# A change to a kernel

A Trainium2 kernel in raw Bass. Each change is traced through the code before it is run; then its result is given, and at the end why.

## The inputs

From the reference program:

~~~python
D_MODEL = 1024
BATCH = 1
SEQ = 1024
DEPTH = 1
N_META = 16
WINDOW = 128
BLOCK = 128
PREFIX = BLOCK
PAD_FRONT = PREFIX - N_META
ATT_HEADS = 8
ATT_KV_HEADS = 2
ATT_HEAD_DIM = 64
ATT_GROUP = ATT_HEADS // ATT_KV_HEADS
ATT_Q = ATT_HEADS * ATT_HEAD_DIM
ATT_KV = ATT_KV_HEADS * ATT_HEAD_DIM
DN_HEADS = 4
DN_HEAD_DIM = 128
DN_W = DN_HEADS * DN_HEAD_DIM
DN_CHUNK = 64
CONV_WIDTH = 4
D_FF = -(-8 * D_MODEL // (3 * 256)) * 256
RMS_EPS = 1e-6
IN_SIZES = (ATT_Q, ATT_KV, ATT_KV, DN_W, DN_W, DN_W, DN_W, DN_HEADS, DN_HEADS, D_MODEL, D_MODEL)
IN_WIDTH = ATT_Q + 2 * ATT_KV + 4 * DN_W + 2 * DN_HEADS + 2 * D_MODEL
kernel_name = "hybrid_swa_sink_gated_deltanet_parallel"
_drawn_inputs = setup_inputs
def setup_inputs(seed: int = 0) -> dict:
    key = jax.random.key(seed)
    ks = jax.random.split(key, 20)
    f32 = jnp.float32
    nrm = lambda k, shape, scale: jax.random.normal(k, shape, f32) * scale
    gain = lambda k, shape: 1.0 + 0.02 * jax.random.normal(k, shape, f32)
    dt = jnp.exp(jax.random.uniform(ks[5], (DEPTH, DN_HEADS), f32, jnp.log(1e-3), jnp.log(1e-1)))
    return {
        "x": nrm(ks[0], (BATCH, SEQ, D_MODEL), 1.0),
        "meta_tokens": nrm(ks[1], (N_META, D_MODEL), 1.0),
        "w_in": nrm(ks[2], (DEPTH, D_MODEL, IN_WIDTH), D_MODEL ** -0.5),
        "b_in": nrm(ks[3], (DEPTH, IN_WIDTH), 0.02),
        "conv_w": nrm(ks[4], (DEPTH, CONV_WIDTH, 3 * DN_W), CONV_WIDTH ** -0.5),
        "a_log": jnp.log(jax.random.uniform(ks[6], (DEPTH, DN_HEADS), f32, 1.0, 16.0)),
        "dt_bias": dt + jnp.log(-jnp.expm1(-dt)),
        "dn_norm_w": gain(ks[7], (DEPTH, DN_HEAD_DIM)),
        "att_sinks": nrm(ks[8], (DEPTH, ATT_HEADS), 1.0),
        "w_att_out": nrm(ks[9], (DEPTH, ATT_Q, D_MODEL), ATT_Q ** -0.5),
        "w_dn_out": nrm(ks[10], (DEPTH, DN_W, D_MODEL), DN_W ** -0.5),
        "w_out": nrm(ks[11], (DEPTH, D_MODEL, D_MODEL), D_MODEL ** -0.5),
        "norm_mix_pre": gain(ks[12], (DEPTH, D_MODEL)),
        "norm_mix_post": gain(ks[13], (DEPTH, D_MODEL)),
        "norm_ffn_pre": gain(ks[14], (DEPTH, D_MODEL)),
        "norm_ffn_post": gain(ks[15], (DEPTH, D_MODEL)),
        "w_ffn_in": nrm(ks[16], (DEPTH, D_MODEL, 2 * D_FF), D_MODEL ** -0.5),
        "w_ffn_out": nrm(ks[17], (DEPTH, D_FF, D_MODEL), D_FF ** -0.5),
    }
def setup_inputs(seed=0):
    import zlib
    import numpy as np
    out = dict(_drawn_inputs(seed))
    spreads = {}
    factors = {'dn_norm_w': 3.496,
     'att_sinks': 8.0,
     'norm_mix_post': 3.344,
     'norm_ffn_pre': 3.471,
     'norm_ffn_post': 4.973}
    for name, (base, spread) in spreads.items():
        noise = np.random.default_rng([zlib.crc32(name.encode()), seed]).standard_normal(out[name].shape)
        drawn = base * np.exp(spread * noise) if base else spread * noise
        out[name] = __import__('jax').numpy.asarray(drawn.astype(out[name].dtype))
    for name, factor in factors.items():
        out[name] = (out[name] * factor).astype(out[name].dtype)
    return out
~~~

## The kernel

This version passes the check below. Parts that the changes do not touch are left out, as marked.

~~~python
import concourse.bass as bass
from concourse import mybir
import numpy as np
F32 = mybir.dt.float32
F32R = mybir.dt.float32r
ACT = mybir.ActivationFunctionType
ALU = mybir.AluOpType
AX = mybir.AxisListType
P = 128
D = 1024
KT = D // P
TOK = 1024
NT = TOK // P
META = 16
LW = META + TOK
HALF = 512
FF = 2816
EPS = 1e-6
NEG = -1.0e30
DH = 4
HD = 64
GRP = 4
# ... lines 23 to 25 left out
R_BIAS, R_BG, R_PRE, R_POST, R_FPRE, R_FPOST, R_DNW, R_CONV = 0, 22, 38, 46, 54, 62, 70, 71
NROWS = R_CONV + 48
# ... lines 28 to 47 left out
def filled(op, c):
    lane = lane_of(op)
    if isinstance(c, int):
# ... lines 51 to 58 left out
def build(nc, x, meta, w_in, b_in, conv_w, a_log, dt_bias, dn_norm_w, att_sinks, w_att, w_dn, w_out,
# ... lines 60 to 72 left out
    def region(start, size):
        cur = [start]
        def take(name, shape, dt=F32):
            n = 4 * int(np.prod(shape[1:]))
            t = at(name, shape, dt, cur[0])
            cur[0] += (n + 31) // 32 * 32
            assert cur[0] <= start + size, (name, cur[0] - start, size)
            return t
        return take
# ... lines 82 to 84 left out
    ident = keep("ident", [P, P])
# ... lines 86 to 92 left out
    params = keep("params", [P, P])
# ... lines 94 to 100 left out
    half = keep("minus_half", [P, 1])
# ... lines 102 to 106 left out
    small = keep("small", [P, 96])
# ... lines 108 to 111 left out
    R2 = R1 + 65536
    R3 = R2 + 32768
    end = nc.sbuf_usable_end
    assert end - R3 >= 12288, (end, R3, end - R3)
    take = region(R0, R1 - R0)
    h_hi = take("h_hi", [P, KT, LW], F32R)
    h_lo = take("h_lo", [P, KT, LW], F32R)
    take = region(R1, R2 - R1)
    aq = take("att_q", [P, GRP, TOK])
    ak = take("att_k", [P, P + TOK])
    av = take("att_v", [P, P + TOK])
    vtok = take("att_v_tokens", [P, NT + 1, P])
    gz = take("dn_gate", [P, DH, TOK])
    kwin = take("k_window", [P, 2, META + 2 * P])
    qblk = take("q_block", [P, 2, GRP, P])
    vwin = [take("v_window0", [P, 2, P])]
    vmeta = take("v_meta", [META, P])
# ... lines 129 to 138 stand in the diff
    cs = take("stored", [P, 2, LW])
    take = region(R3, end - R3)
    sqc = take("qk_squares", [P, 2, LW])
    take = region(R0, R1 - R0)
    qkv = take("qkv", [P, 2, 12, P])
    names = ["X1", "X2", "X3", "X4", "X5", "X6", "X7", "X8", "En", "Ninv", "TT0", "t1", "DT", "DL", "attT0",
             "vb0", "kd0", "Z", "vn", "o1", "op", "osq", "on", "S"]
    buf = {k: take("b_" + k, [P, DH, P]) for k in names}
    vwin.append(take("v_window1", [P, 2, P]))
    where = dict(Dn="X1", B="X1", DnT="X2", BT="X2", D2="X3", D8="X3", B2="X3", D2T="X4", B2T="X4", D4="X5",
                 B4="X5", D4T="X6", M1="X7", M3="X7", W1="X7", W3="X7", M2="X8", M4="X8", W2="X8")
    for k, v in where.items():
        buf[k] = buf[v]
    take = region(R3, end - R3)
    buf.update({k: take("b_" + k, [P, DH, P]) for k in ("TT1", "attT1", "vb1", "kd1")})
    take = region(R2, R3 - R2)
    ya = take("y_att", [P, GRP, TOK])
    yd = take("y_dn", [P, DH, TOK])
    take = region(R0, R1 - R0)
    y_hi = take("y_hi", [P, KT, TOK], F32R)
    y_lo = take("y_lo", [P, KT, TOK], F32R)
    take = region(R1, R2 - R1)
    m_hi = take("m_hi", [P, KT, TOK], F32R)
    m_lo = take("m_lo", [P, KT, TOK], F32R)
    take = region(R2, R3 - R2)
    gin = take("gates_in", [P, 2, 2, TOK])
    mt = take("merge_parts", [P, 2, TOK])
    take = region(R2, R3 - R2)
    oT = take("o_T", [P, KT, TOK])
    take = region(R3, end - R3)
# ... lines 169 to 171 left out
    take = region(R0, R1 - R0)
    xtok = take("x_tokens", [P, NT, D])
    take = region(R0, R1 - R0)
    f_hi = take("f_hi", [P, KT, TOK], F32R)
    f_lo = take("f_lo", [P, KT, TOK], F32R)
    take = region(R1, R2 - R1)
    u_hi = take("u_hi", [P, KT, TOK], F32R)
    u_lo = take("u_lo", [P, KT, TOK], F32R)
    take = region(R2, R3 - R2)
    facc = take("ffn_sum", [P, KT, TOK])
    take = region(R3, end - R3)
    sg = take("silu_gate", [P, TOK])
    up = take("hidden", [P, TOK])
    take = region(R0, R1 - R0)
    x2b = take("x2_back", [P, KT, TOK])
    otile = take("out_tile", [P, 4, D])
    ps = nc.alloc_psum_tensor("ps", [P, 8, HALF], F32)
# ... lines 189 to 195 left out
    x_in = [sem("x_in0"), sem("x_in1")]
    x_sum, x_rs, x_nrm, x_tr, x_wt, x_hi, x_lo = (sem("x_sum"), sem("x_rs"), sem("x_nrm"), sem("x_tr"), sem("x_wt"),
                                                  sem("x_hi"), sem("x_lo"))
    par_in, par_tr, par_ok, wd_in, wd_h, wd_l = (sem("par_in"), sem("par_tr"), sem("par_ok"), sem("wd_in"),
                                                 sem("wd_h"), sem("wd_l"))
    consts, bc_in = sem("consts"), sem("bc_in")
# ... lines 202 to 228 left out
    TR = nc.tensor.transpose
    MM = nc.tensor.matmul
    def wait(eng, s, value):
        if isinstance(value, int) and value <= 0:
            return
        eng.wait_ge(s, value)
    def settle(eng):
        eng.wait_ge(consts, 1)
    def steps(eng, first, last, body, peel=0):
        for n in range(first, first + peel):
            body(n, n // 2, n % 2)
        s = first + peel
        if s == last:
            return
        assert (last - s) % 2 == 0
        if last - s == 2:
            for n in (s, s + 1):
                body(n, n // 2, n % 2)
            return
        with eng.Fori(0, (last - s) // 2) as i:
            for u in (0, 1):
                body(i * 2 + (s + u), i + (s + u) // 2, (s + u) % 2)
# ... lines 251 to 255 left out
    def delta_bank(op):
        return ps[:, 5 + lane_of(op), :].rearrange("p (h c) -> p h c", h=DH)
    def banks(b, n=2):
        return ps[:, b:b + n, :].rearrange("p a b -> p (a b)")
    def split_hi(n1, m1, u1):
        wait(nc.scalar, raw_in[u1], (m1 + 1) * 48)
        wait(nc.scalar, mm_done, n1 - 1)
        nc.scalar.activation(whi[:, u1], raw[:, u1], ACT.Copy).then_inc(w_hi, 1)
    def split_lo(n1, m1, u1):
        wait(nc.vector, w_hi, n1 + 1)
# ... lines 266 to 268 left out
    def dense(n, m, u, hi, lo, c0, nk=KT, meta_cols=False, ks=None, bank=0):
        if ks is None:
            wait(nc.tensor, w_lo, n + 1)
            wait(nc.tensor, evac[u], m)
            ks = list(range(nk))
        last = None
        groups = [(4 * u + bank + b, c0 + b * HALF, HALF) for b in range(2)]
        if meta_cols:
            groups.append((4 * u + 2, 0, META))
        for b, c, w in groups:
            for k in ks:
                for i, (a, mv) in enumerate(((whi, hi), (whi, lo), (wlo, hi))):
                    last = MM(ps[:, b, 0:w], a[:, u, k, :], mv[:, k, c:c + w],
                              start=(k == ks[0] and i == 0), stop=(k == ks[-1] and i == 2))
        return last
    block = nc.Block()
# ... lines 285 to 292 stand in the diff
        for dst, cnt, src in ((GRP, 18, b_in[K0:DAB0]), (R_BG, 16, b_in[G0:G0 + 2048]), (R_PRE, 8, n_pre),
                              (R_POST, 8, n_post), (R_FPRE, 8, f_pre), (R_FPOST, 8, f_post), (R_DNW, 1, dn_norm_w),
                              (R_CONV, 48, conv_w.rearrange("k c -> (k c)"))):
            sp.dma_start(prow[dst:dst + cnt, :], src.rearrange("(t p) -> t p", p=P)).then_inc(par_in, 16)
        def load(n, m, u, pieces):
            wait(sp, w_lo, n - 1)
            for dst, src in pieces:
                sp.dma_start(dst, src).then_inc(raw_in[u], 48 // len(pieces))
        def w_cols(w, c):
            return w[:, bass.ds(c, P)].rearrange("(k p) c -> p k c", p=P)
        def kv_w(n, m, u):
            load(n, m, u, [(raw[:, u], w_cols(w_in, (n - N_KV) * P + K0))])
        def q_w2(n, m, u):
            j = n - N_Q
            wait(sp, w_lo, n - 1)
            for g in range(2):
                sp.dma_start(raw[:, u, :, g * HD:(g + 1) * HD],
                             w_in[:, bass.ds(j * HD + g * GRP * HD, HD)].rearrange("(k p) c -> p k c", p=P)
                             ).then_inc(raw_in[u], 16 + 16 * g)
        def dn_w(n, m, u):
            load(n, m, u, [(raw[:, u], w_cols(w_in, (n - N_DN) * P + DN0))])
        def g_w(n, m, u):
            load(n, m, u, [(raw[:, u], w_cols(w_in, (n - N_G) * P + G0))])
        def merge_w(n, m, u):
            wait(sp, w_lo, n - 1)
            c = (n - N_MERGE) * P
            for g in range(2):
                src = w_att[g * GRP * HD:(g + 1) * GRP * HD, bass.ds(c, P)].rearrange("(j p) c -> p j c", p=HD)
                sp.dma_start(raw[g * HD:(g + 1) * HD, u, 0:4, :], src).then_inc(raw_in[u], 16)
            sp.dma_start(raw[:, u, 4:8, :], w_dn[:, bass.ds(c, P)].rearrange("(k p) c -> p k c", p=P)
# ... lines 323 to 337 stand in the diff
        dn_w(N_DN + 1, N_DN // 2, 1)
        def store_qkv(j, parity):
            sp.wait_ge(silu_ok, j + 1)
            sp.dma_start(qkv_d[bass.ds(j, 1)].rearrange("a p c -> p (a c)"), cs[:, parity, :]).then_inc(stored[parity], 16)
        def dn_step(n, m, u):
            dn_w(n, m, u)
            store_qkv(n - 2 - N_DN, u)
        steps(sp, N_DN + 2, N_DZ, dn_step)
        def dz_w(n, m, u):
            load(n, m, u, [(raw[:, u], w_cols(w_in, (n - N_DZ) * P + DZ0))])
            if n < N_DZ + 2:
# ... lines 349 to 353 left out
        def g_step(n, m, u):
            if not (isinstance(n, int) and n >= N_MERGE):
# ... lines 356 to 359 left out
            sp.dma_start(gate_d[bass.ds(n - 2 - N_G, 1)].rearrange("a p c -> p (a c)"), cs[:, u, 0:TOK]
# ... lines 361 to 368 left out
        def chunk_load(c, m, u):
            if isinstance(c, int) and c == 2:
                sp.wait_ge(full[lane_of("dS")], filled("dS", 0))
            elif not (isinstance(c, int) and c == 1):
                wait(sp, full[lane_of("P1")], filled("P1", c - 2))
            sp.dma_start(qkv[:, u], qkv_d[:, :, bass.ds((c - 1) * P + META, P)].rearrange("t p c -> p t c")
                         ).then_inc(qkv_in[u], 16)
        steps(sp, 1, NT + 1, chunk_load, peel=2)
        def gates_load(n, m, u):
            if isinstance(n, int) and n < N_MERGE + 2:
# ... lines 379 to 383 left out
            for g in range(2):
                sp.dma_start(gin[:, u, g, :], gate_d[bass.ds(j + 8 * g, 1)].rearrange("a p c -> p (a c)")
# ... lines 386 to 397 left out
        def ffn_weights(n0, s0, sz):
# ... lines 399 to 401 left out
            def out_w2(n, m, u):
                load(n, m, u, [(raw[:, u, 0:sz, :],
                                w_fo[s0 * P:(s0 + sz) * P, bass.ds((n - n0 - 2 * sz) * P, P)]
# ... lines 405 to 422 left out
        def out_store(t, m, u):
            sp.wait_ge(ot_ok, t + 1)
            sp.dma_start(out[bass.ds(t * P, P), :], otile[:, u, :]).then_inc(out_st[u], 16)
# ... lines 426 to 429 left out
    def _(pool):
        g = nc.gpsimd
        g.memset(ones[:], 1.0)
        g.memset(half[:], -0.5)
        g.memset(small[:, 4:5], 1.0 / D)
# ... lines 435 to 437 left out
        g.memset(ident[:], 0.0)
# ... lines 439 to 444 left out
        g.affine_select(out=ident[:], in_=ident[:], compare_op=ALU.not_equal, fill=1.0, base=0,
# ... lines 446 to 452 left out
        b3 = blocks16[:].rearrange("p (b c) -> p b c", c=16)
        g.affine_select(out=b3, in_=b3, compare_op=ALU.is_ge, fill=0.0, base=0,
                        pattern=[[-16, 8], [0, 16]], channel_multiplier=1)
        g.drain()
        g.affine_select(out=b3, in_=b3, compare_op=ALU.is_ge, fill=0.0, base=15,
                        pattern=[[16, 8], [0, 16]], channel_multiplier=-1)
        g.affine_select(out=band[:, META:META + P], in_=band[:, META:META + P], compare_op=ALU.is_gt, fill=NEG,
                        base=0, pattern=[[1, P]], channel_multiplier=-1)
        g.affine_select(out=band[:, META + P:], in_=band[:, META + P:], compare_op=ALU.is_ge, fill=NEG,
                        base=0, pattern=[[-1, P]], channel_multiplier=1)
        g.drain()
# ... lines 464 to 487 stand in the diff
        def qk_square(j, m, u):
            pool.wait_ge(silu_ok, j + 1)
            if not (isinstance(j, int) and j < 2):
                pool.wait_ge(qk_sum, j - 1)
            g.tensor_tensor(sqc[:, u, :], cs[:, u, :], cs[:, u, :], ALU.mult).then_inc(qk_sq, 1)
        steps(pool, 0, 2 * DH, qk_square, peel=2)
        pool.wait_ge(dz_ok, DH)
        g.tensor_scalar(gz[:], gz[:], params[:, R_DNW:R_DNW + 1], None, ALU.mult).then_inc(gz_ok, 1)
        pool.wait_ge(norm_ok, 1)
        g.tensor_tensor(rr[:], rr[:], half[:].unsqueeze(2).to_broadcast([P, NT + 1, 8]), ALU.pow)
        g.drain()
        pool.wait_ge(cols_ok, 3)
        g.tensor_tensor(cols[:, :, 16:20], cols[:, :, 40:44], rr[:, :, 4:8], ALU.mult)
        g.tensor_scalar(cols[:, :, 32:36], rr[:, :, 0:4], float(P) ** -0.5, None, ALU.mult)
        g.drain()
        g.tensor_tensor(cols[:, :, 12:16], cols[:, :, 16:20], rr[:, :, 4:8], ALU.mult)
        g.tensor_tensor(cols[:, :, 36:40], cols[:, :, 32:36], cols[:, :, 32:36], ALU.mult)
        g.drain()
        g.tensor_scalar(cols[:, :, 12:16], cols[:, :, 12:16], -1.0, None, ALU.mult)
        g.drain()
        g.tensor_tensor(cols[:, :, 28:32], cols[:, :, 12:16], cols[:, :, 20:24], ALU.mult)
        g.drain()
        OF, OE = small[:, 44:48], small[:, 48:52]
        S2, S2S = ([scols[:, s, o:o + 4] for s in range(2)] for o in (12, 16))
        def front_cols(c, u):
            g.tensor_copy(fcols[:, u, :], cols[:, bass.ds(c, 1), 0:20].rearrange("p a c -> p (a c)")
                          ).then_inc(col_ok, 1)
        def scan_cols(c, u):
            g.tensor_copy(scols[:, u, :], cols[:, bass.ds(c, 1), 20:40].rearrange("p a c -> p (a c)"))
# ... lines 517 to 520 left out
        def plus_one(dst, src, c, signal, L=P):
            pool.wait_ge(free[lane_of(src)], filled(src, c))
            g.tensor_tensor(buf[dst][0:L, :, 0:L], buf[src][0:L, :, 0:L],
                            ident[0:L, 0:L].unsqueeze(1).to_broadcast([L, DH, L]), ALU.add).then_inc(signal, 1)
        def out_norm(c, u):
            pool.wait_ge(ored_ok, c)
            g.tensor_tensor(OE, OE, S2S[u], ALU.mult)
            g.drain()
            g.tensor_scalar(OE, OE, 1.0 / P, EPS, ALU.mult, ALU.add)
            g.drain()
            g.tensor_tensor(OE, OE, half[:].to_broadcast([P, 4]), ALU.pow)
            g.drain()
            g.tensor_tensor(OF, OE, S2[u], ALU.mult)
            g.drain()
            g.tensor_tensor(buf["on"][:], buf["op"][:], OF.unsqueeze(2).to_broadcast([P, DH, P]),
                            ALU.mult).then_inc(on_ok, 1)
        def windows(c, u, first=False):
            if not first:
                pool.wait_ge(s_full, att_filled("O1", c - 2))
            g.tensor_copy(kwin[:, u, META:], ak[:, bass.ds((c - 1) * P, 2 * P)])
            g.tensor_copy(vwin[u][:], vtok[:, bass.ds(c - 1, 2), :])
            g.tensor_copy(qblk[:, u], aq[:, :, bass.ds((c - 1) * P, P)]).then_inc(win_ok, 1)
        def probs(c, i):
            pool.wait_ge(rec_ok, (c - 1) * 4 + (i + 1))
            pb = prob[:, i % 2]
            g.tensor_tensor(pb, pb, small[:, 56 + 2 * (i % 2):58 + 2 * (i % 2)].unsqueeze(2)
                            .to_broadcast([P, 2, META + 2 * P]), ALU.mult).then_inc(pr_ok, 1)
# ... lines 548 to 576 left out
        def merge_add(n, m, u):
            pool.wait_ge(evac[u], m + 1)
            wait(pool, m_l, n - N_MERGE)
            g.tensor_tensor(mt[:, 0, :], mt[:, 0, :], mt[:, 1, :], ALU.add).then_inc(mrg, 1)
        steps(pool, N_MERGE, N_OUT, merge_add, peel=2)
        def sum_squares(base, count):
            for k in range(count):
# ... lines 584 to 586 left out
                else:
                    g.drain()
                    g.tensor_tensor(acc[:], acc[:], sqt[:], ALU.add).then_inc(o_acc, 1)
        def rms_pow(r):
            pool.wait_ge(n_add, r)
            g.tensor_tensor(small[:, 0:8], small[:, 8:16], half[:].to_broadcast([P, 8]), ALU.pow).then_inc(n_pow, 1)
# ... lines 593 to 601 left out
        for sz in FF_GROUPS:
            def hidden_lo(j, m, u, done=done, n0=n0):
                pool.wait_ge(u_h, j + (done + 1))
                g.tensor_tensor(u_lo[:, bass.ds(j, 1), :].rearrange("p a c -> p (a c)"), up[:],
                                u_hi[:, bass.ds(j, 1), :].rearrange("p a c -> p (a c)").bitcast(F32),
                                ALU.subtract).then_inc(u_l, 1)
            steps(pool, 0, sz, hidden_lo)
            done += sz
            n0 += 2 * sz + KT
        sum_squares(2 * KT, KT)
        rms_pow(3)
# ... lines 613 to 629 stand in the diff
        def bias(base, j):
            return params[:, bass.ds(j + base, 1)]
        def kv_out(n, m, u):
            split_hi(*after(n, m, u))
            act.wait_ge(mm_done, n + 1)
            dst = (ak, av)[n]
            a.activation(dst[:, P:], banks(4 * u), ACT.Identity, bias=params[:, GRP + n:GRP + n + 1])
            a.activation(dst[:, P - META:P], ps[:, 4 * u + 2, 0:META], ACT.Identity,
                         bias=params[:, GRP + n:GRP + n + 1]).then_inc(evac[u], 1)
        kv_out(0, 0, 0)
        kv_out(1, 0, 1)
        def q_out(n, m, u):
            split_hi(*after(n, m, u))
            act.wait_ge(mm_done, n + 1)
            settle(act)
            a.activation(aq[:, bass.ds(n - N_Q, 1), :].rearrange("p a c -> p (a c)"), banks(4 * u), ACT.Identity,
                         bias=bias(0, n - N_Q)).then_inc(evac[u], 1)
        steps(act, N_Q, N_DN, q_out)
        def silu_conv(j, parity):
            act.wait_ge(conv_ok, j + 1)
            if not isinstance(j, int):
# ... lines 651 to 653 left out
            if not isinstance(j, int) or 2 <= j < 10:
# ... lines 655 to 659 left out
        def dn_out(n, m, u):
            split_hi(*after(n, m, u))
            j = n - N_DN
            if not (isinstance(n, int) and n == N_DN):
# ... lines 664 to 667 left out
            settle(act)
            a.activation(rawc[:, u, 3 + META:], banks(4 * u), ACT.Identity, bias=b)
            a.activation(rawc[:, u, 3:3 + META], ps[:, 4 * u + 2, 0:META], ACT.Identity, bias=b).then_inc(evac[u], 1)
        act.wait_ge(consts, 3)
        act.wait_ge(x_lo, NT + 1)
        steps(act, N_DN, N_DN + 8, dn_out, peel=4)
        steps(act, N_DN + 8, N_DZ, dn_out, peel=4)
        def dz_out(n, m, u):
# ... lines 676 to 680 left out
            a.activation(gz[:, n - N_DZ, :], banks(4 * u), ACT.Silu, bias=bias(R_BIAS, n - N_DZ + 18)).then_inc(dz_ok, 1)
# ... lines 682 to 684 left out
        def gate_out(n, m, u):
# ... lines 686 to 688 left out
            settle(act)
            a.activation(cs[:, u, 0:TOK], banks(4 * u), ACT.Sigmoid, bias=bias(R_BG, n - N_G)).then_inc(silu_ok, 1)
# ... lines 691 to 719 left out
        def exps(c, i):
            act.wait_ge(nm_ok, (c - 1) * 4 + (i + 1))
            s = i % 2
            for h in range(2):
                a.activation(prob[:, s, h, :], prob[:, s, h, :], ACT.Exp, scale=HD ** -0.5,
                             bias=tiny[:, 56 + 4 * s + h:57 + 4 * s + h], accum_out=tiny[:, 64 + 4 * s + h:65 + 4 * s + h])
            a.activation(tiny[:, 66 + 4 * s:68 + 4 * s], tiny[:, 58 + 4 * s:60 + 4 * s], ACT.Exp).then_inc(ex_ok, 1)
        def probs_T(c, kv):
            act.wait_ge(p_full, (c - 1) * 2 + (kv + 2))
            a.activation(pt[0:META, 0, :], ps[0:META, APB, :], ACT.Copy)
            a.activation(pt[:, 1:3, :], ps[:, APB + 1:APB + 3, :], ACT.Copy).then_inc(p_free, 1)
        def att_out(c, kv):
            act.wait_ge(s_full, att_filled(f"O{kv}", c))
            settle(act)
            a.activation(ya[kv * HD:(kv + 1) * HD, :, bass.ds((c - 1) * P, P)],
                         ps[kv * HD:(kv + 1) * HD, AS, :].rearrange("p (j c) -> p j c", j=GRP),
# ... lines 736 to 742 left out
        def out_squares(c):
            act.wait_ge(free[lane_of("P2")], filled("P2", c))
            for h in range(DH):
                last = a.activation(buf["osq"][:, h, :], buf["op"][:, h, :], ACT.Square,
                                    accum_out=small[:, 48 + h:49 + h])
# ... lines 748 to 782 left out
        def merge_hi(n, m, u):
            split_hi(*after(n, m, u))
            act.wait_ge(mrg, n - N_MERGE + 1)
            settle(act)
            a.activation(m_hi[:, bass.ds(n - N_MERGE, 1), :].rearrange("p a c -> p (a c)"), mt[:, 0, :],
                         ACT.Copy).then_inc(m_h, 1)
        steps(act, N_MERGE, N_OUT, merge_hi, peel=0)
        def square(src, idx):
            settle(act)
            wait(act, o_acc, idx)
            a.activation(sqt[:], src, ACT.Square).then_inc(o_sq, 1)
        def out_evac(n, m, u):
            split_hi(*after(n, m, u))
            act.wait_ge(mm_done, n + 1)
            if isinstance(n, int) and n == N_OUT:
                act.wait_ge(m_l, KT)
            settle(act)
            dst = oT[:, bass.ds(n - N_OUT, 1), :].rearrange("p a c -> p (a c)")
            a.activation(dst, banks(4 * u), ACT.Copy).then_inc(evac[u], 1)
            a.drain()
            square(dst, n - N_OUT)
        steps(act, N_OUT, N_FF, out_evac, peel=2)
# ... lines 805 to 811 left out
        for gi, sz in enumerate(FF_GROUPS):
            def gate(n, m, u, n0=n0, done=done):
                split_hi(*after(n, m, u))
                if u == 0:
                    act.wait_ge(mm_done, n + 1)
                    act.wait_ge(f_l, KT)
                    wait(act, up_ok, m - n0 // 2 + done)
                    a.activation(sg[:], banks(0), ACT.Silu).then_inc(sg_ok, 1)
                    a.drain().then_inc(evac[0], 1)
                else:
                    j = m - n0 // 2
                    act.wait_ge(up_ok, j + (done + 1))
                    settle(act)
                    a.activation(u_hi[:, bass.ds(j, 1), :].rearrange("p a c -> p (a c)"), up[:],
                                 ACT.Copy).then_inc(u_h, 1)
            steps(act, n0, n0 + 2 * sz, gate, peel=2)
# ... lines 828 to 836 left out
            n0 = n1 + KT
        for k in range(KT):
            act.wait_ge(fa_ok, k + 1)
            square(facc[:, k, :], 2 * KT + k)
        def out_copy(t, m, u):
            act.wait_ge(ot_ps, t + 1)
            if not (isinstance(t, int) and t < 2):
                act.wait_ge(out_st[u], m * 16)
            a.activation(otile[:, u, :], banks(2 * u), ACT.Copy).then_inc(ot_ok, 1)
        steps(act, 0, NT, out_copy, peel=2)
    @block.vector
# ... lines 848 to 868 stand in the diff
        split_lo(1, 0, 1)
        steps(dve, 2, N_DN, lambda n, m, u: split_lo(n, m, u))
        split_lo(N_DN, N_DN // 2, 0)
        def conv(n, m, u):
            split_lo(*after(n, m, u))
            j = n - N_DN
            dve.wait_ge(evac[u], m + 1)
            if not (isinstance(n, int) and n < N_DN + 2):
                dve.wait_ge(silu_ok, j - 1)
            v.tensor_scalar(cv[:, u, :], rawc[:, u, 0:LW], params[:, bass.ds(j + R_CONV, 1)], None, ALU.mult)
            for k in range(1, 4):
                v.drain()
                last = v.scalar_tensor_tensor(cv[:, u, :], rawc[:, u, k:k + LW],
                                              params[:, bass.ds(j + (R_CONV + 12 * k), 1)], cv[:, u, :],
                                              ALU.mult, ALU.add)
            last.then_inc(conv_ok, 1)
        steps(dve, N_DN, N_DZ, conv, peel=2)
        dve.wait_ge(dab_mm, 1)
        dve.wait_ge(bc_in, 64)
        v.tensor_tensor(dab_b[:, 0:4], dab_b[:, 0:4], dtb[:], ALU.add)
        v.drain()
        v.tensor_tensor(dabx[:], ps[:, 3, 0:8 * (NT + 1)].rearrange("p (t c) -> p t c", c=8),
                        dab_b[:].unsqueeze(1).to_broadcast([P, NT + 1, 8]), ALU.add).then_inc(dab_add, 1)
        dve.wait_ge(qk_sum, 2 * DH)
        v.tensor_scalar(rr[:].rearrange("p t c -> p (t c)"), ps[:, 7, 0:8 * (NT + 1)], EPS, None,
                        ALU.add).then_inc(norm_ok, 1)
# ... lines 895 to 898 left out
        v.tensor_scalar(dabe[:, :, 4:8], dabe[:, :, 4:8], 1.0, None, ALU.add)
        v.drain()
        v.tensor_tensor(dabx[:, :, 0:4], dabx[:, :, 0:4], dabe[:, :, 0:4], ALU.add)
        v.reciprocal(cols[:, :, 40:44], dabe[:, :, 4:8])
        v.tensor_scalar(tiny[:, 52:56], tiny[:, 48:52], -1.0, None, ALU.mult)
        v.drain()
        v.tensor_tensor(cols[:, :, 0:4], dabx[:, :, 0:4], tiny[:, 52:56].unsqueeze(1).to_broadcast([P, NT + 1, 4]),
                        ALU.mult).then_inc(dab_g, 1)
# ... lines 907 to 909 left out
        c36 = [ps[:, 3, 128 * i:128 * i + 36].rearrange("p (t c) -> p t c", c=4) for i in range(2)]
# ... lines 911 to 916 left out
        v.tensor_copy(vtok[:, 1:, :], banks(AS).rearrange("p (t c) -> p t c", c=P)).then_inc(s_free, 1)
        dve.wait_ge(p_full, 1)
        v.tensor_copy(vmeta[:], ps[0:META, APB, 0:P]).then_inc(p_free, 1)
# ... lines 920 to 924 left out
        def exponents(c, u, L=P):
# ... lines 926 to 928 left out
            v.scalar_tensor_tensor(buf["DL"][0:L, :, 0:L], buf["t1"][0:L, :, 0:L], -1.0,
                                   mask_low[0:L, 0:L].unsqueeze(1).to_broadcast([L, DH, L]),
                                   ALU.mult, ALU.add).then_inc(a2_ok, 1)
            v.tensor_tensor(buf["DT"][0:L, :, 0:L], buf["t1"][0:L, :, 0:L],
                            mask_up[0:L, 0:L].unsqueeze(1).to_broadcast([L, DH, L]), ALU.add).then_inc(a1_ok, 1)
            v.drain()
        def minus_a(c, u, L=P):
# ... lines 936 to 938 left out
            for h in range(DH):
                last = v.scalar_tensor_tensor(buf["t1"][0:L, h, 0:L], delta_bank("KK")[0:L, h, 0:L],
                                              fcols[0:L, u, 12 + h:13 + h], buf["DL"][0:L, h, 0:L],
                                              ALU.mult, ALU.mult)
            last.then_inc(free[lane], 1)
        def diagonal(c, L=P):
            v.tensor_tensor(buf["Dn"][0:L, :, 0:L], buf["t1"][0:L, :, 0:L],
                            blocks16[0:L, 0:L].unsqueeze(1).to_broadcast([L, DH, L]), ALU.mult).then_inc(dn_ok, 1)
        def att_T(c, u):
            dve.wait_ge(dt_ok, c + 1)
            evac_of("KQ", c, lambda b: v.tensor_tensor(buf[f"attT{u}"][:], b, buf["DT"][:], ALU.mult))
        def values(c, u, L=P):
            evac_of("vT", c, lambda b: v.tensor_tensor(
                buf[f"vb{u}"][0:L], b[0:L], fcols[0:L, u, 16:20].unsqueeze(2).to_broadcast([L, DH, P]), ALU.mult))
        def keys(c, u, L=P):
            evac_of("kT", c, lambda b: v.tensor_tensor(
                buf[f"kd{u}"][0:L], b[0:L], fcols[0:L, u, 8:12].unsqueeze(2).to_broadcast([L, DH, P]), ALU.mult))
        def copy_of(op, c, L=P):
            evac_of(op, c, lambda b: v.tensor_copy(buf[op][0:L, :, 0:L], b[0:L, :, 0:L]))
        def add_of(op, prev, c, L=P):
            evac_of(op, c, lambda b: v.tensor_tensor(buf[op][0:L, :, 0:L], b[0:L, :, 0:L], buf[prev][0:L, :, 0:L],
                                                     ALU.add))
# ... lines 961 to 982 left out
        def z_rows(c, u):
# ... lines 984 to 986 left out
            for h in range(DH):
                last = v.scalar_tensor_tensor(buf["Z"][:, h, :], delta_bank("KS")[:, h, :], scols[:, u, 8 + h:9 + h],
                                              buf[f"vb{u}"][:, h, :], ALU.mult, ALU.add)
            last.then_inc(free[lane], 1)
        def state_out(c, u):
            evac_of("P1", c, lambda b: v.tensor_tensor(
                buf["o1"][:], b, scols[:, u, 0:4].unsqueeze(2).to_broadcast([P, DH, P]), ALU.mult))
        def state(c, u):
            lane = lane_of("dS")
            dve.wait_ge(full[lane], filled("dS", c))
            for h in range(DH):
                last = v.scalar_tensor_tensor(buf["S"][:, h, :], buf["S"][:, h, :], scols[:, u, 4 + h:5 + h],
                                              delta_bank("dS")[:, h, :], ALU.mult, ALU.add)
            last.then_inc(free[lane], 1)
            v.drain()
        def out_sum(c):
            evac_of("P2", c, lambda b: v.tensor_tensor(buf["op"][:], b, buf["o1"][:], ALU.add))
        def gated(c):
            evac_of("oT", c, lambda b: v.tensor_tensor(yd[:, :, bass.ds((c - 1) * P, P)], b,
                                                       gz[:, :, bass.ds((c - 1) * P, P)], ALU.mult))
        def scores(c, i):
# ... lines 1008 to 1011 left out
            mask = band_now if isinstance(c, int) and c == 1 else band
            v.tensor_tensor(pb, ps[:, AS:AS + 2, 0:META + 2 * P],
                            mask[:].unsqueeze(1).to_broadcast([P, 2, META + 2 * P]), ALU.add).then_inc(s_free, 1)
# ... lines 1015 to 1019 left out
            v.scalar_tensor_tensor(t0, t0, HD ** -0.5, sink[:, kh:kh + 2], ALU.mult, ALU.max)
            v.drain()
            v.tensor_scalar(tiny[:, 56 + 4 * s:58 + 4 * s], t0, -1.0, None, ALU.mult)
            v.tensor_tensor(tiny[:, 58 + 4 * s:60 + 4 * s], sink[:, kh:kh + 2], t0, ALU.subtract).then_inc(nm_ok, 1)
        def denominators(c, i):
            s = i % 2
            dve.wait_ge(ex_ok, (c - 1) * 4 + (i + 1))
            v.tensor_tensor(tiny[:, 76 + 2 * s:78 + 2 * s], tiny[:, 64 + 4 * s:66 + 4 * s],
                            tiny[:, 66 + 4 * s:68 + 4 * s], ALU.add)
            v.drain()
            v.reciprocal(small[:, 56 + 2 * s:58 + 2 * s], tiny[:, 76 + 2 * s:78 + 2 * s]).then_inc(rec_ok, 1)
# ... lines 1031 to 1077 left out
        for i, src in enumerate((ya, yd)):
            dve.wait_ge(y_h, i + 1)
            v.tensor_tensor(y_lo[:, 4 * i:4 * i + 4, :], src[:], y_hi[:, 4 * i:4 * i + 4, :].bitcast(F32),
                            ALU.subtract).then_inc(y_l, 1)
        def merge_mul(n, m, u):
# ... lines 1083 to 1086 left out
            v.tensor_tensor(mt[:, 0, :], banks(4 * u), gin[:, u, 0, :], ALU.mult)
            v.tensor_tensor(mt[:, 1, :], banks(4 * u + 2), gin[:, u, 1, :], ALU.mult).then_inc(evac[u], 1)
            dve.wait_ge(m_h, n - N_MERGE + 1)
            v.tensor_tensor(m_lo[:, bass.ds(n - N_MERGE, 1), :].rearrange("p a c -> p (a c)"), mt[:, 0, :],
                            m_hi[:, bass.ds(n - N_MERGE, 1), :].rearrange("p a c -> p (a c)").bitcast(F32),
# ... lines 1092 to 1094 left out
        def rms(r):
            dve.wait_ge(n_mm, r)
            v.tensor_scalar(small[:, 8:16], ps[:, 7, 0:8], 1.0 / D, EPS, ALU.mult, ALU.add).then_inc(n_add, 1)
            dve.wait_ge(n_pow, r)
            v.tensor_tensor(sqt[:].rearrange("p (t c) -> p t c", c=P), ident[:].unsqueeze(1).to_broadcast([P, NT, P]),
                            small[:, 0:8].unsqueeze(2).to_broadcast([P, NT, P]), ALU.mult).then_inc(n_dg, 1)
            dve.wait_ge(n_bc, r)
            v.tensor_copy(rb[:], banks(5)).then_inc(n_rb, 1)
            v.drain()
        rms(1)
        for k in range(KT):
            v.scalar_tensor_tensor(oT[:, k, :], oT[:, k, :], params[:, R_POST + k:R_POST + k + 1], rb[:],
                                   ALU.mult, ALU.mult)
            dve.wait_ge(xt_ps, k + 1)
            v.drain()
            v.tensor_tensor(oT[:, k, :], oT[:, k, :], banks(2 * (k % 2)), ALU.add).then_inc(x2_ok, 1)
        rms(2)
        for k in range(KT):
            if k >= 2:
                dve.wait_ge(f_l, k - 1)
            v.scalar_tensor_tensor([sg, up][k % 2][:], oT[:, k, :], params[:, R_FPRE + k:R_FPRE + k + 1], rb[:],
                                   ALU.mult, ALU.mult).then_inc(fw, 1)
        n0, done = N_FF, 0
        for gi, sz in enumerate(FF_GROUPS):
            def prod(n, m, u, n0=n0, done=done):
                split_lo(*after(n, m, u))
                if u == 1:
# ... lines 1122 to 1124 left out
                    wait(dve, u_l, j + done)
                    v.tensor_tensor(up[:], banks(4), sg[:], ALU.mult).then_inc(up_ok, 1)
                    v.drain().then_inc(evac[1], 1)
            steps(dve, n0, n0 + 2 * sz, prod, peel=2)
            n1 = n0 + 2 * sz
            def down(n, m, u, n1=n1, gi=gi, split=True):
# ... lines 1131 to 1133 left out
                dst = facc[:, bass.ds(n - n1, 1), :].rearrange("p a c -> p (a c)")
                if gi == 0:
                    if isinstance(n, int) and n == n1:
                        dve.wait_ge(x2_st, 16)
                    last = v.tensor_copy(dst, banks(4 * u))
                else:
                    last = v.tensor_tensor(dst, dst, banks(4 * u), ALU.add)
# ... lines 1141 to 1143 left out
            if gi == 0:
                steps(dve, n1, n1 + KT, down, peel=2)
# ... lines 1146 to 1152 left out
                down(n1 + KT - 1, (n1 + KT - 1) // 2, 1, split=False)
            done += sz
            n0 = n1 + KT
        rms(3)
        dve.wait_ge(x2_back, 16)
        for k in range(KT):
            v.scalar_tensor_tensor(facc[:, k, :], facc[:, k, :], params[:, R_FPOST + k:R_FPOST + k + 1], rb[:],
                                   ALU.mult, ALU.mult)
            v.drain()
            v.tensor_tensor(facc[:, k, :], facc[:, k, :], x2b[:, k, :], ALU.add).then_inc(x3_ok, 1)
    @block.tensor
# ... lines 1164 to 1180 stand in the diff
        steps(pe, N_Q, N_DN, lambda n, m, u: dense(n, m, u, h_hi, h_lo, META).then_inc(mm_done, 1))
        def conv_in_mm(n, m, u):
            dense(n, m, u, h_hi, h_lo, META, meta_cols=True).then_inc(mm_done, 1)
        def with_sums(n, m, u):
            conv_in_mm(n, m, u)
            j = n - N_DN - 2
            pe.wait_ge(qk_sq, j + 1)
            for t in range(NT + 1):
                c = max(0, META + (t - 1) * P)
                last = MM(ps[:, 7, bass.ds(j + 8 * t, 1)], sqc[:, u, c:c + P], ones[:, 0:1], start=True, stop=True)
            last.then_inc(qk_sum, 1)
# ... lines 1192 to 1195 left out
        for t in range(NT + 1):
            c = max(0, META + (t - 1) * P)
            for k in range(KT):
                for i, (h, w) in enumerate(((h_hi, wd_hi), (h_hi, wd_lo), (h_lo, wd_hi))):
                    last = MM(ps[:, 3, 8 * t:8 * t + 8], h[:, k, c:c + P], w[:, k, :],
                              start=(k == 0 and i == 0), stop=(k == KT - 1 and i == 2))
        last.then_inc(dab_mm, 1)
        plain = lambda n, m, u: dense(n, m, u, h_hi, h_lo, META).then_inc(mm_done, 1)
# ... lines 1204 to 1208 left out
        MM(ps[:, 3, 0:36].rearrange('p (t c) -> p t c', c=4), upper[:], g_all, start=True, stop=True)
        MM(ps[:, 3, 128 + 4:128 + 36].rearrange('p (t c) -> p t c', c=4), ones[:], cols[:, 1:, 0:4], start=True, stop=True)
        MM(ps[:, 3, 128:128 + 4], ones[0:META, :], cols[0:META, 0, 0:4], start=True, stop=True).then_inc(cum_mm, 1)
# ... lines 1212 to 1214 left out
        for t in range(NT):
            last = TR(banks(AS)[:, t * P:(t + 1) * P], av[:, P + t * P:2 * P + t * P], ident[:])
        last.then_inc(s_full, 1)
        TR(ps[0:META, APB, 0:P], av[:, P - META:P], ident[:]).then_inc(p_full, 1)
        def fill(op, c, L, make, *waits):
            lane = lane_of(op)
            pe.wait_ge(free[lane], filled(op, c) - 1) if not (isinstance(c, int) and filled(op, c) == 1) else None
# ... lines 1222 to 1229 left out
        def own(op, c, u, L=P, *waits):
# ... lines 1231 to 1233 left out
            eye = ident[0:L, 0:L]
# ... lines 1235 to 1238 left out
            make = {"gam": lambda h: MM(bank(h), fcols[0:L, u, h:h + 1].to_broadcast([L, L]), upper[0:L, 0:L],
# ... lines 1240 to 1242 left out
                    "vT": lambda h: TR(delta_bank("vT")[0:L, h, :], q(8 + h), ident[:]),
                    "kT": lambda h: TR(delta_bank("kT")[0:L, h, :], q(4 + h), ident[:]),
                    "DnT": lambda h: TR(bank(h), X("Dn", h), eye),
                    "Ninv": lambda h: TR(bank(h), X("M4", h), eye)}
# ... lines 1247 to 1251 left out
        def scan_of(op, c, u, *waits):
# ... lines 1253 to 1257 left out
            if op == "oT":
                fill(op, c, P, lambda h: TR(delta_bank(op)[:, h, :], X("on", h), ident[:]), *waits)
            else:
                fill(op, c, P, lambda h: MM(delta_bank(op)[:, h, :], *pair[op](h), start=True, stop=True), *waits)
        def score(c, i, u):
# ... lines 1263 to 1268 left out
            for j in range(2):
                last = MM(ps[:, AS + j, 0:META + 2 * P], qblk[r, u, j0 + j, :], kwin[r, u, :], start=True, stop=True)
            last.then_inc(s_full, 1)
        def prob_T(c, i):
# ... lines 1273 to 1276 left out
            for j in range(2):
                o = slice((j0 + j) * P, (j0 + j + 1) * P)
                TR(ps[0:META, APB, o], prob[:, i % 2, j, 0:META], ident[:])
                for b in range(2):
                    last = TR(ps[:, APB + 1 + b, o], prob[:, i % 2, j, META + b * P:META + (b + 1) * P], ident[:])
            if i % 2:
                last.then_inc(p_full, 1)
        def att_out(c, kv, u):
# ... lines 1285 to 1288 left out
            MM(ps[r, AS, :], vmeta[:, r], pt[0:META, 0, :], start=True, stop=False)
            MM(ps[r, AS, :], vwin[u][:, 0, r], pt[:, 1, :], start=False, stop=False)
            MM(ps[r, AS, :], vwin[u][:, 1, r], pt[:, 2, :], start=False, stop=True).then_inc(s_full, 1)
# ... lines 1292 to 1372 left out
        def merge(n, m, u):
            wait(pe, w_lo, n + 1)
            wait(pe, evac[u], m)
# ... lines 1376 to 1380 left out
        def rms(r, slot_tiles):
# ... lines 1382 to 1384 left out
            for t in range(NT):
                last = MM(ps[:, 7, t:t + 1], acc[:, t * P:(t + 1) * P], ones[:, 0:1], start=True, stop=True)
            last.then_inc(n_mm, 1)
            pe.wait_ge(n_dg, r)
            for b in range(2):
                last = MM(ps[:, 5 + b, :], ones[:], sqt[:, b * HALF:(b + 1) * HALF], start=True, stop=True)
# ... lines 1391 to 1393 left out
        for k in range(KT):
            if k >= 2:
                pe.wait_ge(x2_ok, k - 1)
            for t in range(NT):
                last = TR(banks(2 * (k % 2))[:, t * P:(t + 1) * P], xtok[:, t, k * P:(k + 1) * P], ident[:])
# ... lines 1399 to 1414 left out
        def out_T(t, m, u):
            if not (isinstance(t, int) and t < 2):
                pe.wait_ge(ot_ok, t - 1)
            for k in range(KT):
                last = TR(banks(2 * u)[:, k * P:(k + 1) * P], facc[:, k, t * P:(t + 1) * P], ident[:])
# ... lines 1420 to 1425 left out
def kernel(**inputs):
# ... lines 1427 to 1438 left out
    result = nc.dram_tensor("out_0", (1, TOK, D), _mybir.dt.float32, kind="ExternalOutput").ap()
# ... lines 1440 to 1442 left out
~~~

## The check

Each version is built for the chip and then run in the instruction-level simulator with its race detector on. The run must end, and the outputs must be finite and agree with the reference within bounds. A version can fail by a data race, a semaphore race, a deadlock, NaN or inf, wrong values, a read of memory that it has not written, or a refusal by the build. The simulator fills memory that was never written with NaN and refuses most reads of bytes that still belong to an earlier tile.

## Change 1, to the kernel above

~~~diff
--- before.py
+++ after.py
@@ -129,10 +129,14 @@
     prob = take("prob", [P, 2, 2, META + 2 * P])
     pt = take("prob_T", [P, 3, GRP * P])
     take = region(R2, R3 - R2)
-    xin = take("x_in", [P, 2, D])
+    xmeta = take("x_meta", [META, D])
     xn = take("x_norm", [P, 2, D])
-    xw = take("x_weighted", [P, 1, D])
+    xw = take("x_weighted", [P, 2, D])
     prow = take("param_rows", [P, P])
+    take = region(R3, end - R3)
+    xsq = take("x_square", [P, D])
+    take = region(R2 - 4 * NT * D, 4 * NT * D)
+    xin = take("x_in", [P, NT, D])
     take = region(R2, R3 - R2)
     rawc = take("conv_in", [P, 2, 3 + LW])
     cv = take("conv_sum", [P, 2, LW])
@@ -285,8 +289,8 @@
     block.__enter__()
     @block.sync
     def _(sp):
-        sp.dma_start(xin[0:META, 0, :], meta).then_inc(x_in[0], 16)
-        sp.dma_start(xin[:, 1, :], x[0:P, :]).then_inc(x_in[1], 16)
+        sp.dma_start(xmeta[:], meta).then_inc(x_in[0], 16)
+        sp.dma_start(xin[:, 0, :], x[0:P, :]).then_inc(x_in[1], 16)
         bq = b_in[Q0:Q0 + 512].rearrange("(g j c) -> g j c", g=2, c=HD)
         sp.dma_start(prow[0:GRP, 0:HD], bq[0]).then_inc(par_in, 16)
         sp.dma_start(prow[0:GRP, HD:P], bq[1]).then_inc(par_in, 16)
@@ -323,15 +327,16 @@
                          ).then_inc(raw_in[u], 16)
         def out_w(n, m, u):
             load(n, m, u, [(raw[:, u], w_cols(w_out, (n - N_OUT) * P))])
+        def x_load(t, m, u):
+            sp.wait_ge(x_in[u], m * 16)
+            sp.dma_start(xin[:, bass.ds(t - 1, 1), :].rearrange("p a c -> p (a c)"),
+                         x[bass.ds((t - 1) * P, P), :]).then_inc(x_in[u], 16)
+        steps(sp, 2, NT + 1, x_load, peel=1)
         kv_w(0, 0, 0)
         kv_w(1, 0, 1)
         for dst, src in ((dab_b, b_in[DAB0:DAB0 + 8]), (dtb, dt_bias), (alog, a_log), (sink, att_sinks)):
             sp.dma_start(dst[:], src.rearrange("(a c) -> a c", a=1).to_broadcast([P, src.shape[0]])).then_inc(bc_in, 16)
         sp.dma_start(wd_raw[:], w_in[:, DAB0:DAB0 + 8].rearrange("(k p) c -> p k c", p=P)).then_inc(wd_in, 16)
-        def x_load(t, m, u):
-            wait(sp, x_nrm, t - 1)
-            sp.dma_start(xin[:, u, :], x[bass.ds((t - 1) * P, P), :]).then_inc(x_in[u], 16)
-        steps(sp, 2, NT + 1, x_load, peel=1)
         for n in range(N_Q, N_DN):
             q_w2(n, n // 2, n % 2)
         dn_w(N_DN, N_DN // 2, 0)
@@ -464,24 +469,31 @@
         g.tensor_copy(band_now[:], band[:])
         g.drain()
         g.memset(band_now[:, META:META + P], NEG).then_inc(consts, 1)
-        def x_rsqrt(t, w):
+        def x_rsqrt(t, u, w=P):
             settle(pool)
             pool.wait_ge(x_sum, t + 1)
-            g.tensor_tensor(small[0:w, 2:3], small[0:w, 0:1], small[0:w, 4:5], ALU.mult)
+            if not (isinstance(t, int) and t < 2):
+                pool.wait_ge(x_nrm, t - 1)
+            g.tensor_tensor(small[0:w, 2:3], small[0:w, u:u + 1], small[0:w, 4:5], ALU.mult)
             g.drain()
             g.tensor_scalar(small[0:w, 2:3], small[0:w, 2:3], EPS, None, ALU.add)
             g.drain()
-            g.tensor_tensor(small[0:w, 3:4], small[0:w, 2:3], half[0:w, :], ALU.pow).then_inc(x_rs, 1)
-        def x_low(t, w, c):
+            g.tensor_tensor(small[0:w, 6 + u:7 + u], small[0:w, 2:3], half[0:w, :], ALU.pow).then_inc(x_rs, 1)
+        def x_low(t, u, c, w=P):
             pool.wait_ge(x_hi, t + 1)
-            g.tensor_tensor(h_lo[:, :, bass.ds(c, w)], xw[:, 0, 0:KT * w].rearrange("p (k c) -> p k c", k=KT),
+            g.tensor_tensor(h_lo[:, :, bass.ds(c, w)], xw[:, u, 0:KT * w].rearrange("p (k c) -> p k c", k=KT),
                             h_hi[:, :, bass.ds(c, w)].bitcast(F32), ALU.subtract).then_inc(x_lo, 1)
-        x_rsqrt(0, META)
-        x_low(0, META, 0)
         def x_step(t, m, u):
-            x_rsqrt(t, P)
-            x_low(t, P, (t - 1) * P + META)
-        steps(pool, 1, NT + 1, x_step)
+            x_rsqrt(t, u)
+            if isinstance(t, int):
+                x_low(0, 0, 0, META)
+            else:
+                x_low(t - 2, u, (t - 3) * P + META)
+        x_rsqrt(0, 0, META)
+        x_rsqrt(1, 1)
+        steps(pool, 2, NT + 1, x_step, peel=1)
+        for t in (NT - 1, NT):
+            x_low(t, t % 2, (t - 1) * P + META)
         pool.wait_ge(x_lo, NT + 1)
         pool.wait_ge(par_tr, 1)
         g.memset(rawc[:, :, 0:3], 0.0).then_inc(consts, 1)
@@ -613,17 +625,32 @@
     @block.scalar
     def _(act):
         a = nc.scalar
-        def x_tile(t, m, u, w=P, c=0):
+        def x_square(t, m, u):
             act.wait_ge(x_in[u], (m + 1) * 16)
-            wait(act, x_nrm, t)
-            a.activation(xw[0:w, 0, :], xin[0:w, u, :], ACT.Square, accum_out=small[0:w, 0:1]).then_inc(x_sum, 1)
+            if not (isinstance(t, int) and t < 2):
+                act.wait_ge(x_rs, t - 1)
+            if isinstance(t, int) and t == 0:
+                src, w = xmeta[:], META
+            else:
+                src, w = xin[:, bass.ds(t - 1, 1), :].rearrange("p a c -> p (a c)"), P
+            settle(act)
+            a.activation(xsq[0:w, :], src, ACT.Square, accum_out=small[0:w, u:u + 1]).then_inc(x_sum, 1)
+        def x_high(t, u, c, w=P):
             act.wait_ge(x_wt, t + 1)
             settle(act)
-            a.activation(h_hi[:, :, bass.ds(c, w)], xw[:, 0, 0:KT * w].rearrange("p (k c) -> p k c", k=KT),
+            a.activation(h_hi[:, :, bass.ds(c, w)], xw[:, u, 0:KT * w].rearrange("p (k c) -> p k c", k=KT),
                          ACT.Copy).then_inc(x_hi, 1)
-            act.wait_ge(x_lo, t + 1)
-        x_tile(0, 0, 0, META, 0)
-        steps(act, 1, NT + 1, lambda t, m, u: x_tile(t, m, u, P, (t - 1) * P + META))
+        def x_step(t, m, u):
+            x_square(t, m, u)
+            if isinstance(t, int):
+                x_high(0, 0, 0, META)
+            else:
+                x_high(t - 2, u, (t - 3) * P + META)
+        x_square(0, 0, 0)
+        x_square(1, 0, 1)
+        steps(act, 2, NT + 1, x_step, peel=1)
+        for t in (NT - 1, NT):
+            x_high(t, t % 2, (t - 1) * P + META)
         split_hi(0, 0, 0)
         act.wait_ge(wd_in, 16)
         a.activation(wd_hi[:], wd_raw[:], ACT.Copy).then_inc(wd_h, 1)
@@ -848,21 +875,38 @@
     def _(dve):
         v = nc.vector
         dve.wait_ge(par_tr, 1)
-        v.tensor_copy(params[:, 0:NROWS], ps[:, 7, 0:NROWS]).then_inc(par_ok, 1)
+        v.tensor_copy(params[:, 0:NROWS], ps[:, 3, 0:NROWS]).then_inc(par_ok, 1)
         v.drain()
-        def x_tile(t, m, u, w=P):
+        def x_norm(t, u):
             dve.wait_ge(x_rs, t + 1)
-            wait(dve, x_tr, t - 1)
-            v.tensor_scalar(xn[0:w, u, :], xin[0:w, u, :], small[0:w, 3:4], None, ALU.mult).then_inc(x_nrm, 1)
+            if isinstance(t, int) and t == 0:
+                src, w = xmeta[:], META
+            else:
+                src, w = xin[:, bass.ds(t - 1, 1), :].rearrange("p a c -> p (a c)"), P
+            v.tensor_scalar(xn[0:w, u, :], src, small[0:w, 6 + u:7 + u], None, ALU.mult).then_inc(x_nrm, 1)
+        def x_weight(t, u, w=P):
             dve.wait_ge(x_tr, t + 1)
-            v.tensor_tensor(xw[:, 0, 0:KT * w].rearrange("p (k c) -> p k c", k=KT),
-                            banks(4 + 0)[:, 0:KT * w].rearrange("p (k c) -> p k c", k=KT),
+            if not (isinstance(t, int) and t < 2):
+                dve.wait_ge(x_lo, t - 1)
+            v.tensor_tensor(xw[:, u, 0:KT * w].rearrange("p (k c) -> p k c", k=KT),
+                            banks(4 + 2 * u)[:, 0:KT * w].rearrange("p (k c) -> p k c", k=KT),
                             params[:, R_PRE:R_PRE + KT].unsqueeze(2).to_broadcast([P, KT, w]),
                             ALU.mult).then_inc(x_wt, 1)
-        x_tile(0, 0, 0, META)
-        x_tile(1, 0, 1)
-        steps(dve, 2, NT, lambda t, m, u: x_tile(t, m, u))
-        x_tile(NT, NT // 2, 0)
+        x_norm(0, 0)
+        x_norm(1, 1)
+        x_weight(0, 0, META)
+        x_norm(2, 0)
+        x_weight(1, 1)
+        x_norm(3, 1)
+        def x_step(t, m, u):
+            x_weight(t - 2, u)
+            v.drain()
+            x_norm(t, u)
+        steps(dve, 4, NT, x_step)
+        x_weight(NT - 2, 0)
+        x_norm(NT, 0)
+        x_weight(NT - 1, 1)
+        x_weight(NT, 0)
         split_lo(0, 0, 0)
         dve.wait_ge(wd_h, 1)
         v.tensor_tensor(wd_lo[:], wd_raw[:], wd_hi[:].bitcast(F32), ALU.subtract).then_inc(wd_l, 1)
@@ -1164,17 +1208,16 @@
     def _(pe):
         pe.wait_ge(consts, 1)
         pe.wait_ge(par_in, 160)
-        TR(ps[:, 7, 0:NROWS], prow[0:NROWS, :], ident[0:NROWS, 0:NROWS]).then_inc(par_tr, 1)
+        TR(ps[:, 3, 0:NROWS], prow[0:NROWS, :], ident[0:NROWS, 0:NROWS]).then_inc(par_tr, 1)
         def x_tile(t, m, u, w=P):
             pe.wait_ge(x_nrm, t + 1)
-            wait(pe, x_wt, t)
-            if isinstance(t, int) and t == 0:
-                pe.wait_ge(par_ok, 1)
+            if not (isinstance(t, int) and t < 2):
+                pe.wait_ge(x_wt, t - 1)
             for k in range(KT):
-                last = TR(banks(4)[:, k * w:(k + 1) * w], xn[0:w, u, k * P:(k + 1) * P], ident[0:w, 0:w])
+                last = TR(banks(4 + 2 * u)[:, k * w:(k + 1) * w], xn[0:w, u, k * P:(k + 1) * P], ident[0:w, 0:w])
             last.then_inc(x_tr, 1)
         x_tile(0, 0, 0, META)
-        steps(pe, 1, NT + 1, x_tile)
+        steps(pe, 1, NT + 1, x_tile, peel=2)
         pe.wait_ge(x_lo, NT + 1)
         for n in range(2):
             dense(n, 0, n, h_hi, h_lo, META, meta_cols=True).then_inc(mm_done, 1)
~~~

### Trace

1. The hunks in order.
   - Layout: `xmeta`, `xn`, a two-slot `xw` and `prow` at R2. `xsq` at R3. `xin` becomes eight tiles in the 32768 bytes below R2.
   - SP: meta goes to `xmeta`, tile 1 to `xin[:, 0]`. `x_load` moves ahead of the weights and waits on `x_in[u]`.
   - Pool: `x_rsqrt` uses sum column u, scratch column 2 and result column 6+u. `x_low` lags two tiles.
   - ACT: `x_square` writes `xsq`. `x_high` lags two tiles.
   - DVE: params are read from bank 3. `x_norm` and `x_weight` are split.
   - PE: params transpose goes to bank 3, tiles to banks 4+2u, and the `par_ok` wait is removed.

2. Layout at R2: 4096 + 8192 + 8192 + 512 = 20992, within 32768. `xsq` takes 4096 of at least 12288 in R3.
   The R1 region holds aq 16384, ak, av and vtok 4608 each, ending at 30208. Then come gz to 46592, kwin 48768, qblk 52864, vwin0 53888, vmeta 54400, prob 58752 and pt 64896.
   `xin` spans 32768 to 65536 and so overlaps gz through pt, not aq, ak, av or vtok.
   Is any overlapped buffer written early? The printed writers of kwin, qblk and vwin are in `windows`, which reads later products. gz is written in `dz_out`, and prob and pt in the attention part. All follow `x_lo` reaching 9. Pool setup lines 435 to 437 and 439 to 444 are left out. No printed line touches the overlap early.

3. SP loads. `steps(sp, 2, NT + 1, x_load, peel=1)` gives t=2 (m=1, u=0), then three trips of t=3/4, 5/6, 7/8.
   - t=2 waits `x_in[0]` >= 16 and writes slot 1.
   - t=3 (m=1, u=1) waits `x_in[1]` >= 16 and writes slot 2.
   - t=4 (m=2) waits for 32. t=8 (m=4) waits for 64 and writes slot 7.

   The Trainium skill's DMA page warns that two DMAs in flight on one semaphore can fill each other's counts. Here each load on `x_in[u]` starts only after the previous one's full count, so no partial count can meet a wait. ACT waits (m+1)*16: t=3 needs 32, the second DMA on `x_in[1]`. This matches. No slot is reused.

4. ACT trips: square 0, square 1, then t=2 does square 2 and `x_high(0, 0, 0, META)`. t=3 does square 3 and high 1 at column (3-3)*128+16 = 16. t=8 does square 8 and high 6 at 656. The tail does high 7 at 784 and high 8 at 912, ending at 1040 = LW.
   Parity is t%2 for t-2 as well. `small[:, u]` is rewritten at t only after `act.wait_ge(x_rs, t - 1)`, so Pool has finished with tile t-2's sum.

5. Pool trips: rsqrt 0, rsqrt 1, then (rsqrt 2, low 0), (rsqrt 3, low 1), up to (rsqrt 8, low 6), low 7, low 8.
   Column 6+u is rewritten after `pool.wait_ge(x_nrm, t - 1)`, so `x_norm(t-2)` has read it. Columns 0, 1, 2, 4, 6 and 7 are distinct. The 1/D constant in column 4 is untouched.

6. DVE trips: norm 0, norm 1, weight 0, norm 2, weight 1, norm 3. `steps(dve, 4, NT, x_step)` runs two trips: (weight 2, norm 4), (weight 3, norm 5), (weight 4, norm 6), (weight 5, norm 7). Then weight 6, norm 8, weight 7, weight 8. Each tile appears once, in counter order.
   - `xn[u]` is overwritten by norm t after weight t-2 waited `x_tr` >= t-1, so PE has read it.
   - `xw[u]` is overwritten by weight t after `x_lo` >= t-1. That increment follows `x_hi` for tile t-2, so both readers are done.

7. PE: tile 0, peeled 1 and 2, then 3 to 8. Tile t >= 2 waits `x_wt` >= t-1, so the DVE read of the same bank pair at t-2 is complete. The other tile uses the other pair: 4,5 against 6,7. `banks(6)` ends at bank 7, in range.
   Could `x_tile(0)` strike the params transpose without the `par_ok` wait? That transpose now uses bank 3 and tile 0 uses bank 4. The first dense groups use banks 0, 1, 2 and 4, 5, 6. The next write of bank 3 comes after `pe.wait_ge(x_lo, NT + 1)`, which follows DVE's params copy through `x_wt`. The removed wait is not missed. DVE's own read of `params` follows `v.drain()`. ACT's and Pool's later reads follow the same `x_wt`, `x_hi`, `x_lo` chain.

8. Is there a cycle? norm 3 needs rsqrt 3, which sits behind low 0, which needs high 0 and weight 0. Weight 0 precedes norm 3 on DVE, and high 0 sits behind square 2, which needs only `x_rs` 1.
   In the middle, norm 5 needs rsqrt 5, which sits behind low 2, high 2 and weight 2, all earlier. square 5 sits behind high 2 and needs `x_rs` 4. rsqrt 5 needs `x_nrm` 4, that is norm 3.
   At the end, norm 8 needs rsqrt 8, behind low 5, high 5 and weight 5, while square 8 needs `x_rs` 7. Weight 8 needs `x_lo` 7, that is low 6, and high 6 waits only for weight 6. No cycle is found.

9. Overlays after the phase. rawc's zeroing touches `xmeta` and `xn` bytes after `pool.wait_ge(x_lo, NT + 1)`. ACT's rawc writes wait for the same count. prow lies under cs, which is written after consts 3, and Pool raised that only after `par_tr`. `sqc` over `xsq` is written by Pool after its `x_sum` waits up to 9, which cover every ACT write there. `gz` follows all `xin` reads by the step 7 chain.

10. Same-engine hazards. Every `x_square` writes the single `xsq`. Square t waits `x_rs` for t-2 only, so squares t-1 and t are two ACT writes to the same bytes with no drain. `xsq` is never read. Both writes are by one engine, whose queue the Trainium skill's TensorE page calls strict FIFO. The measured stale cases on its VectorE page are reads after writes, and the skill does not say that two writes can swap.
    Likewise on Pool, the pow of tile t-1 reads `small[0:w, 2:3]` and rsqrt t rewrites it with no drain. This is a write after a read, each Q7 core keeping its own partitions in order. Every read-after-write there has a `g.drain()`. Neither pair can change a value, but a detector strict about same-engine pairs could name the `xsq` one. It stays as the residual risk.

11. Operands: `xmeta[:]` has 16 partitions starting at 0. ACT and DVE read SBUF with a register offset inside `xin`, in range up to slot 7. The x-phase Pool operands are all in SBUF. Bank 3 holds 119 fp32 columns. Nothing illegal is seen.

12. Counts, slots, banks and columns agree on first, middle and last trips, and no cycle exists. The riskiest new access is the reuse of `xw[u]` and of banks 4+2u. It is closed by `dve.wait_ge(x_lo, t - 1)` and `pe.wait_ge(x_wt, t - 1)`. The unsynchronised repeat writes of `xsq` are the only remaining doubt, as a possible race report. The forecast is that the version passes.

Verdict before the run: it passes the check (chance of passing: 80 in 100).

### Result

The version failed with a data race.

~~~text
RaceCondition: Single-core race (core 0)
WRITE(x_square_94) without proper synchronization with prior op WRITE(x_square_94) which is Activation instruction #1, but this WRITE is only synchronized with Activation instructions through #0.
Prior Instruction I-1367 : ACT Activation wait:S[consts]>=1 out=[dt.float32@x_square_94_set:[[1024, 16], [1, 1024]], dt.float32@small_74_set:[[96, 16], [1, 1]]] in=[dt.float32@x_meta_90_set:[[1024, 16], [1, 1024]], 0, 1, 0] func=ActivationFunctionType.Square  update:S[x_sum]++1
Current Instruction I-1370 : ACT Activation wait:S[consts]>=1 out=[dt.float32@x_square_94_set:[[1024, 128], [1, 1024]], dt.float32@small_74_set+1:[[96, 128], [1, 1]]] in=[dt.float32@x_in_95_set:[[8192, 128], [1, 1024]], 0, 1, 0] func=ActivationFunctionType.Square  update:S[x_sum]++1
~~~

## Trying a fix

Step 10 named this pair: I-1367 is square 0, Activation #1, and I-1370 is square 1, known only to follow #0, both writing `xsq`. A slot per parity lets the existing `x_rs` wait order them. Pool's shared `small[0:w, 2:3]` gets the same cure, using freed column 3.

~~~diff
--- before.py
+++ after.py
@@ -135,5 +135,5 @@
     prow = take("param_rows", [P, P])
     take = region(R3, end - R3)
-    xsq = take("x_square", [P, D])
+    xsq = take("x_square", [P, 2, D])
     take = region(R2 - 4 * NT * D, 4 * NT * D)
     xin = take("x_in", [P, NT, D])
@@ -475,9 +475,9 @@
             if not (isinstance(t, int) and t < 2):
                 pool.wait_ge(x_nrm, t - 1)
-            g.tensor_tensor(small[0:w, 2:3], small[0:w, u:u + 1], small[0:w, 4:5], ALU.mult)
+            g.tensor_tensor(small[0:w, 2 + u:3 + u], small[0:w, u:u + 1], small[0:w, 4:5], ALU.mult)
             g.drain()
-            g.tensor_scalar(small[0:w, 2:3], small[0:w, 2:3], EPS, None, ALU.add)
+            g.tensor_scalar(small[0:w, 2 + u:3 + u], small[0:w, 2 + u:3 + u], EPS, None, ALU.add)
             g.drain()
-            g.tensor_tensor(small[0:w, 6 + u:7 + u], small[0:w, 2:3], half[0:w, :], ALU.pow).then_inc(x_rs, 1)
+            g.tensor_tensor(small[0:w, 6 + u:7 + u], small[0:w, 2 + u:3 + u], half[0:w, :], ALU.pow).then_inc(x_rs, 1)
         def x_low(t, u, c, w=P):
             pool.wait_ge(x_hi, t + 1)
@@ -635,5 +635,5 @@
                 src, w = xin[:, bass.ds(t - 1, 1), :].rearrange("p a c -> p (a c)"), P
             settle(act)
-            a.activation(xsq[0:w, :], src, ACT.Square, accum_out=small[0:w, u:u + 1]).then_inc(x_sum, 1)
+            a.activation(xsq[0:w, u, :], src, ACT.Square, accum_out=small[0:w, u:u + 1]).then_inc(x_sum, 1)
         def x_high(t, u, c, w=P):
             act.wait_ge(x_wt, t + 1)
~~~

Square t now shares bytes only with square t-2, whose `x_sum` Pool awaited before raising `x_rs` to t-1. Scratch column 2+u is reused after `x_nrm` reaches t-1, which follows the pow of t-2. The two slots take 8192 bytes of at least 12288. No semaphore count changes. A second race hidden by this early stop, or an early user of the overlaid `x_in` bytes in a left-out line, is the remaining risk, so a pass is likely. Chance of passing: 86 in 100.

The patched version passed the check.

The run confirms that the patched version passes; it was not run on a chip. The patch gives neighbouring squares different bytes, leaves squares t and t-2 ordered by the `x_rs` wait, and keeps the overlap of tiles. It gives up 4096 more bytes in R3 and scratch column 3. "lets the existing `x_rs` wait order them" is false of squares 0 and 1: they skip that wait and now write different bytes. The column hunk was not tested alone.

## Why change 1 failed

The rule comes from the message: on ACT, a second write of the same bytes needs proof that the first completed. In the earlier kernel the square went into `xw[0:w, 0, :]`, where `wait(act, x_nrm, t)` and the closing `act.wait_ge(x_lo, t + 1)` gave that proof. A chip would not be harmed: the unread squares run in FIFO order, and the two sums go to different columns.

The trace in hindsight. Step 10 went wrong. It found the right pair, then argued from strict FIFO and from `xsq` being unread, and kept it only as a residual risk. That argument answers whether a value changes, not whether the race detector accepts the pair. It also said square t waits for t-2, but squares 0 and 1 have no `x_rs` wait at all. The printed code gave a pattern to compare with, though its waits also protect readers on other engines: `square` waits on `o_acc` before it rewrites `sqt`, and the old `x_tile` waited on `x_lo` before the next square.

Step 12 repeated the error: it ranked the well-guarded reuse of `xw[u]` and of banks 4+2u as the riskiest access.

Step 10 also dismissed Pool's column 2. From t = 2 on, rsqrt t rewrites it with only norm t-2 proved, and rsqrt 1 rewrites it with no proof at all that the pow of tile 0 is done. The message shows two writes, and this pair is a read and then a write; whether the detector would have reported it was not tested. The patched version does not have it: with column `2 + u`, `x_nrm >= t - 1` covers the pow of t-2. On a chip, both operands start at partition 0, so each core meets only its own partitions; the hazard that the Trainium skill's GPSIMD page describes is between different cores.

To carry over. When a change splits a serial tile loop so that consecutive tiles overlap on one engine, check every shared scratch buffer, even one never read, for a wait or a drain proving that its previous conflicting access completed, or give neighbouring tiles separate slots and check for the same proof where a slot is reused. Include the peeled first tiles, where waits are skipped.
